# A change to a kernel

A Trainium2 kernel in raw Bass. Each change is traced through the code before it is run; then its result is given, and at the end why.

## The inputs

From the reference program:

~~~python
D_MODEL = 1024
BATCH = 1
SEQ = 256
DEPTH = 1
HEAD_DIM = 64
ROPE_DIM = HEAD_DIM // 4
ROPE_THETA = 500000.0
DIFF_HEADS = 4
DIFF_V_DIM = 2 * HEAD_DIM
NSA_HEADS = 8
NSA_KV_HEADS = 2
NSA_GROUP = NSA_HEADS // NSA_KV_HEADS
N_BRANCH = 3
CMP_BLOCK = 32
CMP_STRIDE = 16
CMP_HIDDEN = 4 * HEAD_DIM
SEL_BLOCK = 64
SEL_TOP_N = 16
WINDOW = 512
D_FF = 2816
Q_BLOCK = 128
SEL_Q_CHUNK = 64
MIX_WIDTH = DIFF_HEADS * DIFF_V_DIM + NSA_HEADS * HEAD_DIM
IN_SIZES = (DIFF_HEADS * 2 * HEAD_DIM, DIFF_HEADS * 2 * HEAD_DIM, DIFF_HEADS * DIFF_V_DIM,
            NSA_HEADS * HEAD_DIM) + (NSA_KV_HEADS * HEAD_DIM,) * 6 + (NSA_HEADS * N_BRANCH,)
IN_WIDTH = sum(IN_SIZES)
EPS = 1e-6
NEG_INF = -1e30
FORCE_SCORE = 1e9
DEPTH_2 = 2
ATTN_HEADS = 16
ATTN_KV_HEADS = 4
ATTN_GROUP = ATTN_HEADS // ATTN_KV_HEADS
ATTN_HEAD_DIM = 64
ATTN_Q_DIM = ATTN_HEADS * ATTN_HEAD_DIM
ATTN_KV_DIM = ATTN_KV_HEADS * ATTN_HEAD_DIM
ATTN_IN_DIM = ATTN_Q_DIM + 2 * ATTN_KV_DIM
WINDOW_2 = 128
def setup_inputs(seed=0):
    out = dict(first_inputs(seed))
    for name, value in second_inputs(seed + 1).items():
        if name != "x":
            out[name + "_2"] = value
    return out
def setup_inputs(seed=0):
    import zlib
    import numpy as np
    out = dict(_drawn_inputs(seed))
    spreads = {}
    factors = {'lambda_k1': 8.0,
     'lambda_q2': 8.0,
     'cmp_pe_k': 8.0,
     'attn_q_gain_2': 7.648,
     'attn_k_gain_2': 8.0,
     'gdn_norm_2': 3.486,
     'ffn_conv_b_2': 5.572,
     'attn_sinks_2': 8.0}
    for name, (base, spread) in spreads.items():
        noise = np.random.default_rng([zlib.crc32(name.encode()), seed]).standard_normal(out[name].shape)
        drawn = base * np.exp(spread * noise) if base else spread * noise
        out[name] = jnp.asarray(drawn.astype(out[name].dtype))
    for name, factor in factors.items():
        out[name] = (out[name] * factor).astype(out[name].dtype)
    return out
~~~

## The kernel

This version passes the check below. Parts that the changes do not touch are left out, as marked.

~~~python
from contextlib import ExitStack
import numpy as _np
import concourse.bass as bass
from concourse import mybir
SEQ, D = 256, 1024
ITEM = 2048
EPS = 1e-6
NEG = -1e30
MIX_Q_ORDER = [0, 4, 1, 5, 2, 6, 3, 7]
ATT_Q_ORDER = [8 * p + 4 * a + j for p in range(2) for j in range(4) for a in range(2)]
ATT_HEADS = [4 * g + h for g in range(4) for h in (0, 2, 1, 3)]
LEVELS = [32, 64]
PARAMS = {"gains": 56, "subln": 1, "gdn_norm": 1, "gdn_conv": 128, "ffn_conv": 144, "ffn_bias": 48, "a_log": 16,
          "dt_bias": 16, "pe": 32, "w2k": 256, "w2v": 128, "lambdas": 256, "qk_gain": 128, "sinks": 16, "small": 448}
CONSTS = {"ident": 128, "causal": 128, "before": 128, "upto": 128, "after": 128, "blocks": 128,
          "neg_eye": 32, "not_below": 32, "cmp_valid": 32, "own_head": 8, "spread": 128, "rope": 32, "inv_freq": 8,
          "ones": 128}
COUNTS = [("ff1", 33), ("mix_in", 15), ("mix_out", 4), ("ff2", 33), ("att_in", 6), ("att_out", 4),
          ("glu1", 36), ("gdn_qkv", 16), ("gdn_z", 8), ("gdn_out", 8), ("glu2", 36)]
FIRST, N_ITEMS = {}, 0
for _name, _n in COUNTS:
    FIRST[_name] = N_ITEMS
    N_ITEMS += _n
FFNS = {"ff1": (22, False, 0), "ff2": (22, False, 22), "glu1": (24, True, 44), "glu2": (24, True, 68)}
TURNS = ["ff1", "mix_out", "att_out", "gdn_out0", "gdn_out1"]
NORMS = ["ff1", "mix_in", "ff2", "att_in", "glu1", "gdn_qkv", "glu2"]
BEHIND = {"ff1": "mix_in", "ff2": "att_in"}
HALVED = ["mix_in", "ff2", "att_in", "glu1", "gdn_qkv", "glu2"]
SCALED_ROWS = ["ff1", "ff2", "glu1", "gdn_qkv", "glu2"]
WHOLE = [(0, 0), (0, 1), (1, 0), (1, 1)]
EARLY = [(0, 0), (1, 0), (0, 1), (1, 1)]
# ... lines 32 to 37 stand in the diff
Z_GATE_AT = [6, 9, 13, 20, 25]
Z_SPLIT_AT = [7, 11, 14, 22, 30]
MIX_ORDER = [9, 0, 1, 2, 3, 11, 12, 13, 14, 4, 5, 6, 7, 8, 10]
ATT_ORDER = [4, 0, 1, 2, 3, 5]
TURN_AT = [3, 4, 5, 6, 10, 11, 12]
def two_blocks(nc, ins, out):
    f32, f32r, bf16 = mybir.dt.float32, mybir.dt.float32r, mybir.dt.bfloat16
    ALU, ACT, AX = mybir.AluOpType, mybir.ActivationFunctionType, mybir.AxisListType
    ctx = ExitStack()
    with ctx:
        def sb(name, shape, dt=f32):
            return ctx.enter_context(nc.sbuf_tensor(name, shape, dt))
        def sem(name):
            return ctx.enter_context(nc.semaphore(name))
        raw = sb("raw", [128, 3, ITEM])
        w_hi = sb("w_hi", [128, 3, ITEM], f32r)
        w_lo = sb("w_lo", [128, 3, ITEM], f32r)
# ... lines 55 to 66 left out
        con = sb("con", [128, sum(CONSTS.values())])
# ... lines 68 to 80 left out
        def C(name):
            return columns(con, CONSTS, name)
# ... lines 83 to 87 left out
        ident = C("ident")
        gains = P("gains").rearrange("p (n k) -> p n k", k=8)
        bank = [ctx.enter_context(nc.psum_tensor(f"bank{i}", [128, 512], f32)) for i in range(8)]
        used = [0]
        def room(*shape):
            n = 1
            for s in shape:
                n *= s
            at = used[0]
            used[0] += n
            assert used[0] <= 15872, used[0]
            flat = arena[:, at:at + n]
            if len(shape) == 1:
                return flat
            names = "abcd"[:len(shape)]
            sizes = {c: s for c, s in zip(names[1:], shape[1:])}
            return flat.rearrange(f"p ({' '.join(names)}) -> p {' '.join(names)}", **sizes)
        used[0] = 0
# ... lines 106 to 111 stand in the diff
        expo = room(3, 512)
        expoT = room(2, 512)
        shared_at = used[0]
        rot = room(4, 224)
        used[0] = shared_at
        v_pad = room(2, 2, 320)
        blockT = expo[:, 0:2, :].rearrange("p a (g c) -> p a g c", g=2)
        hidden = room(4, 32)
        hidden2 = room(4, 32)
        kc_diag = room(2, 16)
        v_cmp = room(128)
        v_diag = room(8, 64)
        cmp_s = room(2, 8, 16)
        mixed = room(1024)
        c_expT = room(2, 128)
        c_sums = expoT
        c_mask = room(2, 16)
        used[0] = 0
        qkv = room(2, 4096)
        qkT = room(16, SEQ)
        g_work = room(5, 512)
# ... lines 133 to 135 left out
        g_spare = room(2, 512)
# ... lines 137 to 198 left out
        par_loaded, con_loaded = sem("par_loaded"), sem("con_loaded")
        post_gain_loaded, stored = sem("post_gain_loaded"), sem("stored")
        w_hi_done, w_lo_done, item_done = sem("w_hi_done"), sem("w_lo_done"), sem("item_done")
        dve_step, act_step, pool_step = sem("dve_step"), sem("act_step"), sem("pool_step")
        x_ready, x_half, y_half = sem("x_ready"), sem("x_half"), sem("y_half")
        squares_ready, variance_ready, rstd_ready = sem("squares_ready"), sem("variance_ready"), sem("rstd_ready")
        rows_ready, turned, turned_hi, turned_lo = sem("rows_ready"), sem("turned"), sem("turned_hi"), sem("turned_lo")
# ... lines 206 to 211 stand in the diff
        setup_hi, setup_done = sem("setup_hi"), sem("setup_done")
        copied = sem("copied")
        keys_zeroed, v_padded = sem("keys_zeroed"), sem("v_padded")
        heads_ready, heads_turned, heads_copied = sem("heads_ready"), sem("heads_turned"), sem("heads_copied")
        head_squares, head_sums, head_normed = sem("head_squares"), sem("head_sums"), sem("head_normed")
        small_product, small_copied = sem("small_product"), sem("small_copied")
# ... lines 218 to 249 left out
        HEADS = {"mix_in": [], "att_in": []}
# ... lines 251 to 262 left out
        UNITS = {name: [n for n, (t, h0, _) in enumerate(groups) if name == "att_in" or h0 >= 4]
# ... lines 264 to 288 left out
        def turn(name):
            return 4 * TURNS.index(name)
        def halves(name, t, k=0):
            return 8 * HALVED.index(name) + 4 * t + k // 2
        def scaled(name, t, h):
            return 4 * SCALED_ROWS.index(name) + 2 * t + h + 1
# ... lines 295 to 315 left out
        def _(sp):
            sp.dma_start(x[:, 0, :], ins["x"][0:128, :]).then_inc(x_loaded[0], 16)
            sp.dma_start(x[:, 1, :], ins["x"][128:256, :]).then_inc(x_loaded[1], 16)
            sp.dma_start(con[:, 0:128], ins["consts"][:, 0:128]).then_inc(con_loaded, 16)
# ... lines 320 to 323 left out
            sp.wait_ge(con_loaded, 16)
            sp.dma_start(con[:, 128:], ins["consts"][:, 128:]).then_inc(con_loaded, 16)
            with sp.Fori(1, N_ITEMS // 3) as r:
                for s in range(3):
                    sp.wait_ge(w_lo_done, 3 * r + s - 2)
                    item = ins["weights"][bass.ds(3 * r + s, 1), :, :]
                    sp.dma_start(raw[:, s, :], item.rearrange("a p n -> p (a n)")).then_inc(slot_loaded[s], 16)
            for i in range(N_ITEMS // 3 * 3, N_ITEMS):
                sp.wait_ge(w_lo_done, i - 2)
# ... lines 333 to 338 left out
        def _(pe):
            def exact(to, w, left, start, stop, moving_w=False):
                w_parts, l_parts = w, left
                pairs = [(w_parts[0], l_parts[0]), (w_parts[0], l_parts[1]), (w_parts[1], l_parts[0])]
                for n, (a, b) in enumerate(pairs):
                    lhsT, rhs = (b, a) if moving_w else (a, b)
                    last = nc.tensor.matmul(to, lhsT, rhs, start=start and n == 0, stop=stop and n == 2)
                return last
            def weights(i, a, b):
                return w_hi[:, i % 3, a:b], w_lo[:, i % 3, a:b]
            def left(k, a=0, b=SEQ):
# ... lines 350 to 359 stand in the diff
                    return nc.tensor.transpose(to, source[:, t, 128 * k:128 * k + 128], ident)
                for t in range(2):
                    for k in range(8):
                        if k % 4 == 0:
                            pe.wait_ge(rows_ready, scaled(name, t, k // 4))
                        last = turn(t, k)
                        if t == 1 and k % 2:
                            last.then_inc(turned, 1)
            def turn_half(name, t):
                if name in RAW_POWERS:
                    pe.wait_ge(x_ready, 2 * NORMS.index(name) + t - 1)
                for k in range(8):
                    if name not in RAW_POWERS and k % 4 == 0:
                        pe.wait_ge(rows_ready, scaled(name, t, k // 4))
                    if t == 1 and k == 4:
                        pe.wait_ge(half_lo, halves(name, 0, 2) + 1)
                    rows = x if name in RAW_POWERS else xn
# ... lines 377 to 382 stand in the diff
                    pe.wait_ge(o_normed, j // 2 + 1)
                else:
                    pe.wait_ge(o_last, 1)
                if j in (4, 5):
                    pe.wait_ge(turned_lo, turn("gdn_out0") + j - 1)
                if j == 3:
# ... lines 389 to 391 left out
                for k in range(2):
                    for t in range(2):
                        rows = slice(2048 + 128 * (2 * j + k), 2176 + 128 * (2 * j + k))
                        last = nc.tensor.transpose(turned_bank(name, at)[:, 256 * k + 128 * t:256 * k + 128 * t + 128],
                                                   qkv[:, t, rows], ident)
                last.then_inc(turned, 1)
# ... lines 398 to 410 stand in the diff
                    to = bank[4 + f % 4]
                    for part in range(2):
# ... lines 413 to 422 stand in the diff
                def down_rows(m, i, t):
                    for h in range(2):
                        for j in range(2):
                            f = 2 * m + j
                            last = exact(bank[2 * t + h][:, :], weights(i, 1024 * j + 512 * h, 1024 * j + 512 * h + 512),
                                         left(8 + f % 4, 128 * t, 128 * t + 128), f == 0, f == n_tiles - 1, True)
# ... lines 429 to 431 left out
                def down(m, i, q):
                    pe.wait_ge(w_lo_done, i + 1 + 6 * q)
# ... lines 434 to 440 left out
                    if name in BEHIND and final:
                        down_rows(m - 1, i - 1, 1).then_inc(item_done, 1)
                    down_rows(m, i, 1).then_inc(item_done, 1)
                ffn_order(pe, name, tile, down)
            def project_small(a, b):
                for kk in range(8):
                    last = exact(bank[7][0:b - a, 0:SEQ], (ws_hi[:, kk, a:b], ws_lo[:, kk, a:b]), left(kk),
                                 kk == 0, kk == 7)
                last.then_inc(small_product, 1)
            def turn_small(n, use):
                pe.wait_ge(small_copied, use + 1)
                for t in range(2):
                    last = nc.tensor.transpose(bank[7][:, 32 * t:32 * t + n], small_T[0:n, 128 * t:128 * t + 128],
                                               ident[0:n, 0:n])
                last.then_inc(gates_ready, 1)
            def project_out(name, behind, halves=1):
                parts = 2 * halves
                def part_rows(h, q, t):
                    i = FIRST[name] + parts * h + q
                    pe.wait_ge(w_lo_done, i + 1)
                    for n in range(4):
                        kk = 4 * q + n
                        if behind in TURNED_EARLY and (h, q, t, n) == (1, parts - 1, 1, 2):
                            turn_half(behind, 0)
                        if h == 0 and halves == 1 and t == 0 and kk % 2 == 0:
                            pe.wait_ge(turned_lo, turn(name) + kk // 2 + 1)
                        if h == 0 and halves == 1 and t == 1 and kk == 0:
                            pe.wait_ge(turned_lo, turn(name) + 3)
                        if h == 0 and halves == 2 and n == 0 and t == 0:
                            pe.wait_ge(turned_lo, turn("gdn_out0") + 2 * q + 2)
                        if q == 0 and halves == 2 and n == 0 and t == 0 and h == 0:
                            pe.wait_ge(r_read_scaled, 4)
                        if q == 0 and halves == 2 and n == 0 and t == 0 and h == 1:
                            pe.wait_ge(r_out_read, 8)
                        last = exact(bank[2 * t + h][:, :], weights(i, 512 * n, 512 * n + 512),
                                     left(kk, 128 * t, 128 * t + 128), kk == 0, kk == 8 * halves - 1, True)
                    return last
                for h in range(2):
                    for q in range(parts - 2 * h):
                        part_rows(h, q, 0)
                        part_rows(h, q, 1).then_inc(item_done, 1)
                        if h == 0 and halves == 2 and q < 2:
                            turn_gated(4 + 2 * q)
                            turn_gated(5 + 2 * q)
                part_rows(1, parts - 2, 0)
                part_rows(1, parts - 1, 0).then_inc(y_done, 1)
                part_rows(1, parts - 2, 1).then_inc(item_done, 1)
                part_rows(1, parts - 1, 1).then_inc(item_done, 1)
            def turn_heads(layer, b, to):
# ... lines 490 to 494 left out
                for j in range(2):
                    for t in range(2):
                        at = 128 * (2 * block + j)
                        last = nc.tensor.transpose(bank[to[b % len(to)]][:, 256 * j + 128 * t:256 * j + 128 * t + 128],
                                                   proj[:, t, at:at + 128], ident)
                last.then_inc(heads_turned, 1)
            def project_rows(i, n, t):
                for kk in range(8):
                    last = exact(bank[4 + n % 3][:, 256 * t:256 * t + 256],
                                 weights(i, 256 * kk, 256 * kk + 256), left(kk, 128 * t, 128 * t + 128),
                                 kk == 0, kk == 7, True)
                return last
            def project_block(i, n, count_before):
                pe.wait_ge(w_lo_done, i + 1)
# ... lines 509 to 511 left out
                last.then_inc(item_done, 1)
            def project_early(name, n, t):
                i = FIRST[name] + n
                pe.wait_ge(w_lo_done, i + 1)
                for kk in range(8):
                    if n == 0 and kk % 2 == 0:
                        pe.wait_ge(half_lo, halves(name, t, kk) + 1)
                    last = exact(bank[4 + n % 3][:, 256 * t:256 * t + 256],
                                 weights(i, 256 * kk, 256 * kk + 256), left(kk, 128 * t, 128 * t + 128),
                                 kk == 0, kk == 7, True)
                if t == 1:
                    last.then_inc(item_done, 1)
            def first_rows(name):
                turn_half(name, 0)
                project_early(name, 0, 0)
                project_early(name, 1, 0)
                turn_half(name, 1)
                project_early(name, 2, 0)
            def scores(layer, n):
# ... lines 531 to 538 left out
                for c in range(count):
                    q, k, half_of, _, _, _ = HEADS[layer][h0 + c]
# ... lines 541 to 545 left out
            def attention(layer):
                groups, base, units, u_base = GROUPS[layer], GROUPS_BEFORE[layer], UNITS[layer], UNITS_BEFORE[layer]
                def turn_expo(u):
# ... lines 549 to 552 left out
                    for b in range(4):
                        last = nc.tensor.transpose(bank[6][:, 128 * b:128 * b + 128],
                                                   expo[:, n % 3, 128 * b:128 * b + 128], ident)
                    last.then_inc(expo_turned, 1)
                def values(u):
                    t, h0, count = groups[units[u]]
                    pe.wait_ge(expoT_ready, u_base + u + 1)
                    if layer == "mix_in" and h0 < 8:
                        for c in range(count):
                            _, _, _, v, _, head = HEADS[layer][h0 + c]
# ... lines 563 to 572 left out
                    for c in range(0, count, 2):
                        _, _, _, v, b, head = HEADS[layer][h0 + c]
# ... lines 575 to 586 left out
                for n in range(len(groups)):
# ... lines 588 to 595 left out
                    if layer == "mix_in" and n == 14:
                        for t in range(2):
                            pe.wait_ge(diff_normed, t + 1)
                        for j in range(2):
                            for k in (2 * j, 2 * j + 1):
                                for t in range(2):
                                    at = 256 * (k % 2) + 128 * t
                                    last = nc.tensor.transpose(bank[j][:, at:at + 128],
                                                               xn[:, t, 128 * k:128 * k + 128], ident)
                            last.then_inc(diff_turned, 1)
                values(len(units) - 1)
            def mixer_projection():
                first_rows("mix_in")
                for p, b in enumerate(MIX_ORDER):
# ... lines 610 to 612 left out
                    elif p == 14:
                        pe.wait_ge(heads_copied, 7)
                        scores("mix_in", 0)
                        pe.wait_ge(w_lo_done, i + 1)
# ... lines 617 to 619 left out
                        project_rows(i, 10, 1).then_inc(item_done, 1)
                    elif b < 11:
                        project_block(i, projections(p), 0)
                    else:
                        kv, part = (b - 11) // 2, (b - 11) % 2
                        pe.wait_ge(w_lo_done, i + 1)
                        pe.wait_ge(c_blocks, kv + 1)
                        for k in range(8):
                            last = exact(bank[kv][0:30, 0:256], weights(i, 256 * k, 256 * k + 256),
                                         (c_block(hT_hi, kv)[:, 8 * part + k, 0:30],
                                          c_block(hT_lo, kv)[:, 8 * part + k, 0:30]),
                                         part == 0 and k == 0, part == 1 and k == 7, True)
                        last.then_inc(item_done, 1)
                    if p == 1:
                        project_small(0, 24)
                        pe.wait_ge(c_twice, 1)
                        for kv in range(2):
                            for g in range(2):
                                for t in range(2):
                                    at = 512 * t + 256 * kv + 128 * g
                                    last = nc.tensor.transpose(
                                        bank[kv][:, 256 * g + 128 * t:256 * g + 128 * t + 128],
                                        mixed[:, at:at + 128], ident)
# ... lines 643 to 647 left out
                    if p in TURN_AT:
                        turn_heads("mix_in", TURN_AT.index(p), [7])
                    if p == 9:
                        pe.wait_ge(c_rows, 2)
                        for kv in range(2):
                            for h in range(2):
                                at = 512 + 256 * kv + 128 * h
                                last = nc.tensor.transpose(bank[2][:, 64 * kv + 32 * h:64 * kv + 32 * h + 30],
                                                           mixed[0:30, at:at + 128], ident[0:30, 0:30])
# ... lines 657 to 672 left out
                    if p == 14:
                        for t in range(2):
                            pe.wait_ge(c_probs, t + 1)
                            last = nc.tensor.transpose(bank[2][:, 128 * t:128 * t + 128],
                                                       cmp_s[:, t].rearrange("p h c -> p (h c)"), ident)
# ... lines 678 to 698 left out
            def attention_projection():
# ... lines 700 to 707 left out
                pe.wait_ge(w_lo_done, i + 1)
# ... lines 709 to 711 left out
                project_rows(i, 5, 1).then_inc(item_done, 1)
# ... lines 713 to 722 left out
            def z_part(n):
                for c in range(z_chunks[0], z_chunks[0] + n):
                    i, t, kk = c // 16, c % 16 // 8, c % 8
                    if c % 16 == 0:
                        pe.wait_ge(w_lo_done, FIRST["gdn_z"] + i + 1)
# ... lines 728 to 731 left out
                    last = exact(bank[3 + 4 * (i % 2)][:, 256 * t:256 * t + 256],
                                 weights(FIRST["gdn_z"] + i, 256 * kk, 256 * kk + 256),
                                 left(kk, 128 * t, 128 * t + 128), kk == 0, kk == 7, True)
                    if c % 16 == 15:
                        last.then_inc(item_done, 1)
                z_chunks[0] += n
            def convolved():
                def rows(j):
# ... lines 740 to 742 left out
                    for t in range(2):
                        for n in range(2):
                            last = nc.tensor.transpose(bank[j % 3][:, 256 * t + 128 * n:256 * t + 128 * n + 128],
                                                       g_conv[j % 3][:, 256 * n + 128 * t:256 * n + 128 * t + 128],
                                                       ident)
                    last.then_inc(g_rows_turned, 1)
                def back(j):
# ... lines 750 to 752 left out
                    for n in range(2):
                        for t in range(2):
                            at = 128 * (2 * j + n)
                            last = nc.tensor.transpose(
                                bank[3 + 4 * (j % 2)][:, 256 * n + 128 * t:256 * n + 128 * t + 128],
                                qkv[:, t, at:at + 128], ident)
                    last.then_inc(g_qk_turned, 1)
                def block_args():
                    pe.wait_ge(g_qk_copied, 8)
                    pe.wait_ge(a_masks, 1)
                    for t in range(2):
# ... lines 764 to 767 left out
                        nc.tensor.matmul(to[:, :], ident, spread(decay_sum[:, t, :], 32), start=False, stop=True)\
# ... lines 769 to 775 left out
                                rows_of = qkT[:, 8 + k, at:at + 32]
                                last = nc.tensor.matmul(bank[5][32 * q:32 * q + 32, 256 * t + 32 * k:256 * t + 32 * k + 32],
                                                        rows_of, rows_of, start=True, stop=True)
                    last.then_inc(a_grams, 1)
                def channels(k):
                    pe.wait_ge(w_lo_done, FIRST["gdn_qkv"] + k + 1)
                    if k >= 3:
# ... lines 783 to 801 stand in the diff
                        pe.wait_ge(g_decay, 1)
                        for t in range(2):
                            nc.tensor.matmul(bank[7][:, 16 * t:16 * t + 16], C("upto"), decay[:, t, :],
                                             start=True, stop=True)
                        nc.tensor.matmul(bank[7][:, 32:48], C("ones"), decay[:, 0, :], start=True, stop=True)\
                            .then_inc(g_sums, 1)
                    if k >= 2:
# ... lines 809 to 985 left out
            pe.wait_ge(con_loaded, 16)
# ... lines 987 to 990 left out
            project_out("mix_out", "ff2")
            ffn("ff2")
            attention_projection()
            attention("att_in")
            project_out("att_out", "glu1")
            ffn("glu1")
# ... lines 997 to 1006 left out
            project_out("gdn_out", "glu2", 2)
            ffn("glu2")
        @block.scalar
        def _(act):
# ... lines 1011 to 1015 left out
            def split(i, r=0):
                if i >= N_ITEMS:
                    return
                act.wait_ge(slot_loaded[i % 3], 16 * (i // 3 + 1) + 16 * r)
                if i >= 3:
                    act.wait_ge(item_done, i - 2 + 3 * r)
                nc.scalar.activation(w_hi[:, i % 3, :], raw[:, i % 3, :], ACT.Copy).then_inc(w_hi_done, 1)
            def turn_out(name, scale, banks=range(4)):
                hi = hT_hi if name == "gdn_out1" else aT_hi
                for j in banks:
# ... lines 1026 to 1034 left out
                    for k in range(0, 2, step):
                        last = nc.scalar.activation(
                            hi[:, 2 * j + k:2 * j + k + step, :].rearrange("p a c -> p (a c)"),
                            source[:, 256 * k:256 * (k + step)], ACT.Copy, scale=scale(2 * j + k))
                    last.then_inc(turned_hi, 1)
            def norm_squares(name):
                n = NORMS.index(name)
# ... lines 1042 to 1048 left out
            def pre_norm(name):
                norm_squares(name)
                n = NORMS.index(name)
# ... lines 1052 to 1059 left out
            def ffn(name):
                n_tiles, conv, f0 = FFNS[name]
                if name not in HALVED:
                    pre_norm(name)
                def tile(f, i, q):
                    gate = bank[4 + f % 4][:, 0:256]
                    act.wait_ge(item_done, i + 1 + 6 * q)
                    tanh_of = gate
                    if conv:
                        tap = P("ffn_conv")[:, 72 * (name == "glu2"):72 * (name == "glu2") + 72]
                        bias = P("ffn_bias")[:, 24 * (name == "glu2"):24 * (name == "glu2") + 24]
# ... lines 1071 to 1081 left out
                    nc.scalar.activation(hT_hi[:, f % 4, :], f_hid[:, f % 2, :], ACT.Copy).then_inc(hid_hi, 1)
# ... lines 1083 to 1092 left out
            def results_done(name, t):
                if t == 0:
                    act.wait_ge(y_done, RESULTS.index(name) + 1)
                else:
                    act.wait_ge(item_done, FIRST[name] + dict(COUNTS)[name])
# ... lines 1098 to 1102 left out
            def turn_half(name, t, tiles=range(8)):
                n = NORMS.index(name)
                for k in tiles:
                    if k % 2 == 0:
                        act.wait_ge(half_turned, halves(name, t, k) + 1)
                    last = nc.scalar.activation(aT_hi[:, k, 128 * t:128 * t + 128], half_bank(t, k), ACT.Copy,
                                                scale=gains[:, n, k:k + 1])
                    if k % 2:
                        last.then_inc(half_hi, 1)
            def row_squares(name, t):
                act.wait_ge(x_ready, 2 * NORMS.index(name) + t - 1)
                nc.scalar.activation(xn[:, t, :], x[:, t, :], ACT.Square, accum_out=sumsq[:, t:t + 1])\
                    .then_inc(squares_ready, 1)
            def into_halves(result, name):
                post_squares(result, (0,))
                split(FIRST[name] + 1)
                turn_half(name, 0)
                post_squares(result, (1,))
                split(FIRST[name] + 2)
                turn_half(name, 1)
                row_squares(name, 0)
                row_squares(name, 1)
            def half_squares(name, t, h):
                if h == 0:
                    act.wait_ge(x_half, 2 * HALF_ADDED.index(name) + t + 1)
                else:
                    act.wait_ge(x_ready, 2 * NORMS.index(name) + t - 1)
# ... lines 1130 to 1132 left out
            def result_squares(name, t, h):
                if h == 0:
                    act.wait_ge(item_done, FIRST[name] + 2)
                else:
                    results_done(name, t)
                nc.scalar.activation(xn[:, t, 512 * h:512 * h + 512], bank[2 * t + h][:, :], ACT.Square,
                                     accum_out=sumsq[:, 2 * t + h:2 * t + h + 1]).then_inc(y_squares, 1)
            def normed_halves(result, name):
                result_squares(result, 0, 0)
                result_squares(result, 1, 0)
# ... lines 1143 to 1156 stand in the diff
                if name != "gdn_qkv":
                    split(FIRST[name] + 1)
                before = 2 if name == "gdn_qkv" else 8
                turn_half(name, 0, range(before))
# ... lines 1161 to 1166 stand in the diff
                act.wait_ge(rstd_ready, RAW_POWERS[layer])
                for t in range(2):
                    last = nc.scalar.activation(proj[:, t, 256 * block:256 * block + 256],
                                                bank[4 + n % 3][:, 256 * t:256 * t + 256], ACT.Copy,
                                                scale=row_rstd[:, t:t + 1])
                last.then_inc(copied, 1)
            def copy_heads(layer, b, banks):
# ... lines 1174 to 1180 left out
                else:
                    at = 2 * ATT_ORDER[b] if layer == "att_in" else 2 * b if b < 2 else 2 * b - 4
                    nc.scalar.activation(heads[:, at:at + 2, :], source, ACT.Copy, scale=scales[b])\
# ... lines 1184 to 1186 left out
                nc.scalar.activation(to[0][0:64], source[0:64], ACT.Copy, scale=scales[b])
                nc.scalar.activation(to[1][64:128], source[64:128], ACT.Copy, scale=scales[b])\
                    .then_inc(heads_copied, 1)
            def mixer_projection():
                for p, b in enumerate(MIX_ORDER):
# ... lines 1192 to 1198 left out
                    if p == 1:
                        for kv in range(2):
                            act.wait_ge(c_turned, kv + 1)
                            rows = bank[kv][:, :].rearrange("p (g c) -> p g c", g=2)
                            nc.scalar.activation(blockT[0:64, kv, :, :], rows[0:64, :, :], ACT.Copy)
                            nc.scalar.activation(blockT[64:128, kv, :, 0:255], rows[64:128, :, 1:256], ACT.Copy)\
# ... lines 1205 to 1212 left out
                    if p in TURN_AT:
                        copy_heads("mix_in", TURN_AT.index(p), [7])
# ... lines 1215 to 1265 left out
            def attention(layer):
                groups, base, units, u_base = GROUPS[layer], GROUPS_BEFORE[layer], UNITS[layer], UNITS_BEFORE[layer]
                exponentials(layer, 2)
                for n in range(len(groups)):
                    if n in units:
                        u = units.index(n)
# ... lines 1272 to 1274 left out
                        nc.scalar.activation(expoT[:, u % 2, :], bank[6][:, :], ACT.Copy)\
# ... lines 1276 to 1282 left out
            def convolved():
                taps = P("gdn_conv").rearrange("p (f t) -> p f t", t=4)
                for k in range(16):
                    act.wait_ge(item_done, FIRST["gdn_qkv"] + k + 1)
                    if k >= 3:
                        act.wait_ge(g_rows_turned, k - 2)
                    for n in range(2):
                        last = nc.scalar.activation(g_conv[k % 3][:, 256 * n:256 * n + 256],
                                                    bank[4 + k % 3][:, 256 * n:256 * n + 256], ACT.Copy,
                                                    scale=taps[:, 2 * k + n, 3:4])
                    last.then_inc(g_scaled, 1)
                    split(FIRST["gdn_qkv"] + k + 3)
# ... lines 1295 to 1318 left out
            def rows_out(j):
                act.wait_ge(g_rows_turned, j + 1)
                nc.scalar.activation(qkv[:, :, 256 * j:256 * j + 256],
                                     bank[j % 3][:, :].rearrange("p (t c) -> p t c", t=2), ACT.Copy, scale=0.5)\
# ... lines 1323 to 1329 left out
            def heads_back(j):
                act.wait_ge(g_qk_turned, j + 1)
                nc.scalar.activation(qkT[:, 2 * j:2 * j + 2, :],
                                     bank[3 + 4 * (j % 2)][:, :].rearrange("p (j c) -> p j c", j=2), ACT.Copy)\
# ... lines 1334 to 1340 left out
            def z_gate(i):
                act.wait_ge(item_done, FIRST["gdn_z"] + i + 1)
# ... lines 1343 to 1357 left out
            def prod_32(b, t):
                act.wait_ge(d_prod, 4 * b + t + 1)
                for a in (32, 96):
                    last = nc.scalar.activation(prod[t][0][a:a + 32, 0:128], bank[4 * t][a:a + 32, 0:128], ACT.Copy)
                last.then_inc(d_prod_copied, 1)
            def prod_64(b, t):
                act.wait_ge(d_prod, 4 * b + 2 + t + 1)
                nc.scalar.activation(prod[t][1][64:128, 0:256], bank[4 * t][64:128, 0:256], ACT.Copy)\
                    .then_inc(d_prod_copied, 1)
            def new_out(b, t):
# ... lines 1368 to 1370 left out
                nc.scalar.activation(recurrent(b)[0][t], bank[2 + 4 * t][:, :], ACT.Copy).then_inc(r_new_copied, 1)
            def state_out(b):
# ... lines 1373 to 1375 left out
                nc.scalar.activation(recurrent(b)[1], bank[3][:, :], ACT.Copy).then_inc(r_state_copied, 1)
# ... lines 1377 to 1405 left out
            def set_up():
                act.wait_ge(par_loaded, 32)
                nc.scalar.activation(ws_hi[:, :, :], P("small").rearrange("p (k c) -> p k c", c=56), ACT.Copy)\
# ... lines 1409 to 1422 left out
            normed_halves("mix_out", "ff2")
            ffn("ff2")
            into_halves("ff2", "att_in")
# ... lines 1426 to 1430 left out
            plain_halves("glu1")
            ffn("glu1")
            plain_halves("gdn_qkv")
# ... lines 1434 to 1451 left out
            plain_halves("glu2")
            ffn("glu2")
        @block.gpsimd
        def _(pool):
# ... lines 1456 to 1544 left out
            nc.gpsimd.tensor_copy(masks[:, 1, :].rearrange("p (h c) -> p h c", h=4), spread(C("after"), 4, 1))
# ... lines 1546 to 1577 left out
        def _(dve):
# ... lines 1579 to 1583 left out
            def split(i, r=0):
                if i >= N_ITEMS:
                    return
                dve.wait_ge(w_hi_done, i + 1 + 3 * r)
                nc.vector.tensor_tensor(w_lo[:, i % 3, :], raw[:, i % 3, :], w_hi[:, i % 3, :].bitcast(f32),
                                        ALU.subtract).then_inc(w_lo_done, 1)
# ... lines 1590 to 1594 left out
            def turn_out(name, scale, banks=range(4)):
                n = TURNS.index(name)
                hi, lo = (hT_hi, hT_lo) if name == "gdn_out1" else (aT_hi, aT_lo)
                for j in banks:
# ... lines 1599 to 1607 left out
                    last.then_inc(turned_lo, 1)
            def pre_norm(name):
                n = NORMS.index(name)
# ... lines 1611 to 1655 left out
            def row_mean(name, t):
                before, order = ROW_SQUARES[name]
                dve.wait_ge(squares_ready, before + order.index((t, 0)) + 1)
                mean(t, 1.0 / D)
            def row_variance(name, t):
                before, order = ROW_SQUARES[name]
                dve.wait_ge(squares_ready, before + order.index((t, 1)) + 1)
# ... lines 1663 to 1669 left out
            def normed_halves(name):
# ... lines 1671 to 1674 left out
                def add(t, h):
                    dve.wait_ge(y_scaled, 2 + EARLY.index((t, h)) + 1)
# ... lines 1677 to 1686 left out
                root = variance(0, 1.0 / D)
                weigh(0, 1)
                dve.wait_ge(rstd_ready, root)
                add(0, 0)
                add(0, 1)
                row_mean(name, 0)
                scale_rows(0, row_variance(name, 0))
# ... lines 1694 to 1703 stand in the diff
                scale_rows(1, root)
                turn_half(name, 0, range(6, 8))
                turn_half(name, 1)
                split(FIRST[name] + 1)
                split(FIRST[name] + 2)
            def add_result(name, t, h):
                if h == 0 and name in FFNS:
                    dve.wait_ge(y_half, 2 * (name == "glu2") + t + 1)
                elif h == 0:
                    dve.wait_ge(item_done, FIRST[name] + dict(COUNTS)[name] // 2)
                elif t == 0:
                    dve.wait_ge(y_done, RESULTS.index(name) + 1)
                else:
                    dve.wait_ge(item_done, FIRST[name] + dict(COUNTS)[name])
# ... lines 1718 to 1720 left out
            def plain_halves(result, name):
                if result in FFNS:
# ... lines 1723 to 1730 left out
                    turn_half(name, 0, range(2))
                    root = row_variance(name, 1)
                    turn_half(name, 0, range(2, 4))
                    scale_rows(1, root)
                    turn_half(name, 0, range(4, 8))
                else:
# ... lines 1737 to 1743 left out
                    turn_half(name, 0, range(4))
                    add_result(result, 1, 1)
                    turn_half(name, 0, range(4, 6))
                    root = row_variance(name, 1)
                    turn_half(name, 0, range(6, 8))
                    scale_rows(1, root)
                turn_half(name, 1)
                split(FIRST[name] + 1)
                split(FIRST[name] + 2)
            def turn_half(name, t, tiles=range(8)):
                n = NORMS.index(name)
                for k in tiles:
                    if k % 2 == 0:
                        dve.wait_ge(half_hi, halves(name, t, k) + 1)
                    rows = slice(128 * t, 128 * t + 128)
                    last = nc.vector.scalar_tensor_tensor(aT_lo[:, k, rows], half_bank(t, k), gains[:, n, k:k + 1],
                                                          aT_hi[:, k, rows].bitcast(f32), ALU.mult, ALU.subtract)
                    if k % 2:
                        last.then_inc(half_lo, 1)
            def into_halves(name, norm, factor):
                n = NORMS.index(name)
                add_normed(norm, factor, 0)
                split(FIRST[name] + 1)
                turn_half(name, 0)
                add_normed(norm, factor, 1)
                split(FIRST[name] + 2)
                turn_half(name, 1)
# ... lines 1771 to 1777 left out
            def ffn(name):
                n_tiles, conv, f0 = FFNS[name]
                if name not in HALVED:
                    pre_norm(name)
                tap = P("ffn_conv")[:, 72 * (name == "glu2"):72 * (name == "glu2") + 72]
# ... lines 1783 to 1808 left out
                def down(m, i, q):
                    if m < n_tiles // 2 - 1 - (name in BEHIND or name == "glu1"):
                        split(i + 3, 2 * q)
                ffn_order(dve, name, tile, down)
            def rope(b, cos, sin):
# ... lines 1814 to 1816 left out
                parts = [rot[:, a, at:at + 64].rearrange("p (t h d) -> p t h d", t=2, d=8) for a in range(4)]
                cos, sin = spread(cos, 4, 2), spread(sin, 4, 2)
                for to, a, c in zip(parts, (x1, x2, x2, x1), (cos, sin, cos, sin)):
                    last = nc.vector.tensor_tensor(to, a, c, ALU.mult)
                link(last)
                nc.vector.tensor_tensor(x1, parts[0], parts[1], ALU.subtract)
                nc.vector.tensor_tensor(x2, parts[2], parts[3], ALU.add).then_inc(heads_ready, 1)
            def mixer_projection():
                table = C("rope").rearrange("p (f t c) -> p f t c", f=2, t=2)
                for p, b in enumerate(MIX_ORDER):
# ... lines 1827 to 1862 left out
                    if p in (6, 8):
                        kv = (p - 6) // 2
                        dve.wait_ge(item_done, FIRST["mix_in"] + p + 1)
# ... lines 1866 to 1904 left out
            def split_half(i, h):
# ... lines 1906 to 1908 left out
                last = nc.vector.tensor_tensor(w_lo[:, i % 3, c], raw[:, i % 3, c], w_hi[:, i % 3, c].bitcast(f32),
                                               ALU.subtract)
                if h == 1:
                    last.then_inc(w_lo_done, 1)
# ... lines 1913 to 1976 left out
            def compressed_blocks():
                pe_terms = P("pe").rearrange("p (v l) -> p v l", v=2)
                for kv in range(2):
                    dve.wait_ge(c_copied, kv + 1)
                    sums = c_sums[:, kv, :].rearrange("p (l c) -> p l c", c=32)
                    for g in range(2):
                        view = blockT[:, kv, g, :].rearrange("p (c l) -> p l c", l=16)[:, 0:16:2, :]
                        for part in range(2):
                            term = spread(pe_terms[:, kv, 8 * part:8 * part + 8], 15)
                            last = nc.vector.tensor_tensor(sums[:, 8 * part:8 * part + 8, 15 * g:15 * g + 15],
                                                           view[:, :, part:part + 15], term, ALU.add)
# ... lines 1988 to 2024 left out
            def convolved():
                taps = P("gdn_conv").rearrange("p (f t) -> p f t", t=4)
                for k in range(16):
# ... lines 2028 to 2038 left out
                    split(FIRST["gdn_qkv"] + k + 3)
# ... lines 2040 to 2060 left out
            def solve_blocks():
# ... lines 2062 to 2072 left out
                for j in range(1, 31):
# ... lines 2074 to 2078 left out
                    if j in Z_GATE_AT:
                        z_gate(Z_GATE_AT.index(j))
                    if j == 30:
                        z_gate(5)
                    if j in Z_SPLIT_AT:
                        split(FIRST["gdn_z"] + 3 + Z_SPLIT_AT.index(j))
# ... lines 2085 to 2223 left out
            def set_up():
# ... lines 2225 to 2227 left out
                dve.wait_ge(con_loaded, 32)
                link(nc.vector.memset(masks[:, :, :], 0.0))
                nc.vector.tensor_copy(ident_b[:, :], ident)
# ... lines 2231 to 2234 left out
                        nc.vector.tensor_copy(rows[:, :, 0, :], spread(C("before"), 2, 1))
# ... lines 2236 to 2251 left out
                for part in (6.28125, 0.0019350051879882812, 3.019916e-07):
                    link(nc.vector.scalar_tensor_tensor(rest, trig[:, 3, :], -part, rest, ALU.mult, ALU.add))
# ... lines 2254 to 2263 left out
            dve.wait_ge(con_loaded, 16)
# ... lines 2265 to 2273 left out
            normed_halves("ff2")
            ffn("ff2")
# ... lines 2276 to 2282 left out
            plain_halves("att_out", "glu1")
            ffn("glu1")
            plain_halves("glu1", "gdn_qkv")
# ... lines 2286 to 2303 left out
            plain_halves("gdn_out", "glu2")
            ffn("glu2")
            for t, h in WHOLE:
                add_result("glu2", t, h)
# ... lines 2308 to 2384 left out
def _constants():
# ... lines 2386 to 2392 left out
    c = {
        "ident": f(i == j),
# ... lines 2395 to 2431 left out
~~~

## The check

Each version is built for the chip and then run in the instruction-level simulator with its race detector on. The run must end, and the outputs must be finite and agree with the reference within bounds. A version can fail by a data race, a semaphore race, a deadlock, NaN or inf, wrong values, a read of memory that it has not written, or a refusal by the build. The simulator fills memory that was never written with NaN and refuses most reads of bytes that still belong to an earlier tile.

## Change 1, to the kernel above

~~~diff
--- before.py
+++ after.py
@@ -32,6 +32,7 @@
 ROW_SQUARES = {"ff2": (4, WHOLE), "glu1": (10, EARLY), "gdn_qkv": (14, WHOLE), "glu2": (18, EARLY)}
 SQUARES_BEFORE = {"ff1": 0, "mix_in": 2, "att_in": 8}
 TURNED_EARLY = {"glu1": "att_out", "glu2": "gdn_out"}
+FLIPPED = ["ff2", "glu1", "gdn_qkv", "glu2"]
 HALF_ADDED = ["ff2", "glu1", "gdn_qkv", "glu2"]
 RAW_POWERS = {"mix_in": 6, "att_in": 16}
 RESULTS = ["ff1", "mix_out", "ff2", "att_out", "glu1", "gdn_out", "glu2"]
@@ -106,6 +107,8 @@
         f_gate = room(2, SEQ)
         f_tanh = room(2, SEQ)
         f_hid = room(2, SEQ)
+        used[0] = 15360
+        flip = room(512)
         used[0] = 0
         proj = room(2, 2816)
         heads = room(12, SEQ)
@@ -206,6 +209,7 @@
         gate_scaled, gate_conv, gate_tanh = sem("gate_scaled"), sem("gate_conv"), sem("gate_tanh")
         hid_ready, hid_hi, hid_lo = sem("hid_ready"), sem("hid_hi"), sem("hid_lo")
         y_done = sem("y_done")
+        flipped, flip_copied = sem("flipped"), sem("flip_copied")
         y_scaled, gate_rows = sem("y_scaled"), sem("gate_rows")
         half_turned, half_hi, half_lo = sem("half_turned"), sem("half_hi"), sem("half_lo")
         y_squares, conv_step, silu_step = sem("y_squares"), sem("conv_step"), sem("silu_step")
@@ -350,10 +354,6 @@
                 if k >= 8:
                     return hT_hi[:, k - 8, a:b], hT_lo[:, k - 8, a:b]
                 return aT_hi[:, k, a:b], aT_lo[:, k, a:b]
-            def keep_clock(to, n):
-                pe.wait_ge(con_loaded, 32)
-                for _ in range(n):
-                    nc.tensor.matmul(to[:, :], ident, con[:, 0:512], start=True, stop=True)
             def turn_rows(name, source):
                 def turn(t, k):
                     to = turned_bank(name, k // 2)[:, 256 * (k % 2) + 128 * t:256 * (k % 2) + 128 * t + 128]
@@ -377,6 +377,34 @@
                     last = nc.tensor.transpose(half_bank(t, k), rows[:, t, 128 * k:128 * k + 128], ident)
                     if k % 2:
                         last.then_inc(half_turned, 1)
+            def flipped_rows(name, t):
+                i = FIRST[name]
+                pe.wait_ge(w_lo_done, i + 1)
+                parts = [w[:, i % 3, :] for w in (w_hi, w_lo)]
+                if name == "gdn_qkv":
+                    parts = [w.rearrange("p (k g c) -> p k g c", k=8, g=2) for w in parts]
+                else:
+                    parts = [w.rearrange("p (g k c) -> p k g c", g=2, k=8) for w in parts]
+                to = bank[4][:, 256 * t:256 * t + 256].rearrange("p (g c) -> p g c", g=2)
+                for k in range(8):
+                    if k % 2 == 0:
+                        pe.wait_ge(half_lo, halves(name, t, k) + 1)
+                    last = exact(to, [w[:, k] for w in parts], left(k, 128 * t, 128 * t + 128), k == 0, k == 7, True)
+                if t == 1:
+                    last.then_inc(flipped, 1)
+            def flip_back(name):
+                pe.wait_ge(flip_copied, FLIPPED.index(name) + 1)
+                for g in range(2):
+                    for t in range(2):
+                        last = nc.tensor.transpose(bank[4][:, 256 * g + 128 * t:256 * g + 128 * t + 128],
+                                                   flip[:, 256 * t + 128 * g:256 * t + 128 * g + 128], ident)
+                last.then_inc(item_done, 1)
+            def halves_flipped(name):
+                if name not in TURNED_EARLY:
+                    turn_half(name, 0)
+                flipped_rows(name, 0)
+                turn_half(name, 1)
+                flipped_rows(name, 1)
             def turn_gated(j):
                 name, at = ("gdn_out0", j) if j < 4 else ("gdn_out1", j - 4)
                 if j < 6:
@@ -398,13 +426,12 @@
             def ffn(name):
                 n_tiles, conv, f0 = FFNS[name]
                 if name in HALVED:
-                    if name not in TURNED_EARLY:
-                        turn_half(name, 0)
-                    keep_clock(bank[4], 4 if name == "ff2" else 2)
-                    turn_half(name, 1)
+                    halves_flipped(name)
                 else:
                     turn_rows(name, xn)
                 def tile(f, i, q):
+                    if f == 0 and name in HALVED:
+                        return
                     pe.wait_ge(w_lo_done, i + 1 + 6 * q)
                     if f0 + f >= 4:
                         pe.wait_ge(hid_ready, f0 + f - 3 + 4 * q)
@@ -413,10 +440,9 @@
                         for k in range(8):
                             at = 1024 * part + 128 * k
                             if f == 0 and part == 0 and k % 2 == 0:
-                                if name in HALVED:
-                                    pe.wait_ge(half_lo, halves(name, 1, k) + 1)
-                                else:
-                                    pe.wait_ge(turned_lo, turn(name) + k // 2 + 1)
+                                pe.wait_ge(turned_lo, turn(name) + k // 2 + 1)
+                            if f == 1 and part == 1 and k == 0 and name in HALVED:
+                                flip_back(name)
                             last = exact(to[:, 256 * part:256 * part + 256], weights(i, at, at + 128), left(k),
                                          k == 0, k == 7)
                     last.then_inc(item_done, 1)
@@ -783,19 +809,17 @@
                         pe.wait_ge(g_conv_ready, k - 2)
                     for n in range(2):
                         for kk in range(8):
-                            if k == 0 and n == 0 and kk % 2 == 0:
-                                pe.wait_ge(half_lo, halves("gdn_qkv", 1, kk) + 1)
                             at = 256 * kk + 128 * n
                             last = exact(bank[4 + k % 3][:, 256 * n:256 * n + 256],
                                          weights(FIRST["gdn_qkv"] + k, at, at + 128), left(kk), kk == 0, kk == 7)
                     last.then_inc(item_done, 1)
-                turn_half("gdn_qkv", 0)
-                keep_clock(bank[4], 1)
-                turn_half("gdn_qkv", 1)
+                halves_flipped("gdn_qkv")
                 for k in range(16):
-                    channels(k)
                     if k == 0:
                         project_small(24, 56)
+                        flip_back("gdn_qkv")
+                    else:
+                        channels(k)
                     if k == 1:
                         turn_small(32, 1)
                     if k == 3:
@@ -1143,14 +1167,18 @@
                 result_squares(result, 0, 1)
                 half_squares(name, 0, 0)
                 half_squares(name, 0, 1)
+                split(FIRST[name] + 1)
                 result_squares(result, 1, 1)
                 turn_half(name, 0, range(6))
                 half_squares(name, 1, 0)
                 half_squares(name, 1, 1)
                 turn_half(name, 0, range(6, 8))
                 turn_half(name, 1)
-                split(FIRST[name] + 1)
+                copy_flipped(name)
                 split(FIRST[name] + 2)
+            def copy_flipped(name):
+                act.wait_ge(flipped, FLIPPED.index(name) + 1)
+                nc.scalar.activation(flip, bank[4][:, :], ACT.Copy).then_inc(flip_copied, 1)
             def plain_halves(name):
                 for t, h in ROW_SQUARES[name][1][:3]:
                     half_squares(name, t, h)
@@ -1161,6 +1189,7 @@
                 half_squares(name, 1, 1)
                 turn_half(name, 0, range(before, 8))
                 turn_half(name, 1)
+                copy_flipped(name)
                 split(FIRST[name] + 2)
             def copy_block(layer, i, n, block):
                 act.wait_ge(item_done, i + 1)
@@ -1694,10 +1723,11 @@
                 dve.wait_ge(y_squares, 8)
                 root = variance(1, 1.0 / D)
                 weigh(1, 1)
+                turn_half(name, 0, range(2))
                 dve.wait_ge(rstd_ready, root)
                 add(1, 0)
                 add(1, 1)
-                turn_half(name, 0, range(4))
+                turn_half(name, 0, range(2, 4))
                 row_mean(name, 1)
                 root = row_variance(name, 1)
                 turn_half(name, 0, range(4, 6))
~~~

### Trace

1. Hunks in order.
 - `FLIPPED` gives each of four norms an index 0 to 3.
 - `flip` is 512 arena columns, 15360 to 15872.
 - New semaphores: `flipped`, `flip_copied`.
 - `keep_clock` goes, with its `con_loaded` 32 wait and its writes to bank 4.
 - PE gains `flipped_rows`, `flip_back`, `halves_flipped`.
 - `ffn` on PE: tile 0 returns early for a halved norm, and tile 1 calls `flip_back` between its parts.
 - GDN: `channels(0)` becomes `project_small` then `flip_back`.
 - ACT: `split(FIRST+1)` moves up in `normed_halves`; `copy_flipped` precedes `split(FIRST+2)`.
 - DVE: two tiles of `turn_half` move above `dve.wait_ge(rstd_ready, root)`.

2. Space. 15360+512 = 15872, and the assertion allows 15872. The attention layout is proj 5632, heads 3072 (8704), expo 1536 (10240), expoT 1024 (11264), v_pad 1280 (12544), two hiddens 256 (12800), kc_diag 32, v_cmp 128, v_diag 512, cmp_s 256, mixed 1024 (14752), c_expT 256, c_mask 32: 15040. No overlap there. The ffn buffers end at 1536. In the GDN layout, qkv 8192 + qkT 4096 + g_work 2560 = 14848, and `g_spare = room(2, 512)` reaches 15872, so its second half is `flip`. Lines 133 to 135 can therefore take no further room.

3. Does `g_spare` collide with `flip`? For gdn_qkv, ACT writes `flip` before its `convolved`, and PE reads it in `flip_back`, which then increments `item_done`. The printed convolution work on ACT starts at `act.wait_ge(item_done, FIRST["gdn_qkv"] + k + 1)`, after that read. For glu2 the copy follows the whole of gdn_out, whose input came from the recurrence. The accesses to `g_spare` themselves are not printed, so this closes only on printed order.

4. Layout of the product. For an ffn the old address is 1024*part + 128*k, matched by `"p (g k c) -> p k g c"`; for GDN it is 256*kk + 128*n, matched by `"p (k g c) -> p k g c"`. With `moving_w=True`, the stationary operand is 128 by 128 activations and the moving one is [128, 2, 128]; the output is 256 fp32 columns of bank 4. k=0 starts and k=7 stops. For t=0 columns 0:256 fill, for t=1 columns 256:512. The second start clears the bank's bits, but the first group has finished and its data stay, as the Trainium skill's PSUM page states (bits are cleared, not data).

5. The way back. `flip[:, 256*t + 128*g ...]` holds tokens by channels; its transpose lands at 256*g + 128*t, which is channels by tokens, exactly where tile 0 (bank 4+0) and `channels(0)` (bank 4, 256*n) used to put it. `flip`, `ident` and the bank are all fp32, so transpose operands are consistent. ACT reads PSUM and writes SBUF, which is legal, and all 512 columns are written beforehand.

6. Ordering on bank 4 and `flip`. PE increments `flipped` on the last t=1 matmul; ACT waits `FLIPPED.index(name) + 1`, copies, and increments `flip_copied`; PE waits for it before overwriting bank 4. For glu2 the values are 4 and 4. The next norm's copy into `flip` waits on a `flipped` that PE issues after the previous `flip_back`. Matmul completions are in program order on PE. Could `half_bank` be bank 4? The old `keep_clock` overwrote bank 4 after `turn_half(name, 0)` without waiting for its readers, and `first_rows` keeps a projection there across `turn_half(name, 1)`. The shared helper therefore cannot use it in either half.

7. Waits that disappeared. Tile 0 waited for `half_lo` of t=1 at every pair; `flipped_rows` waits for all four pairs of both t, so `left(k)` over 256 columns is ready for tile 1 and `project_small`. The latter also writes bank 7 only after the same readers of the halves. Tile 0's `w_lo_done` wait is in `flipped_rows`. Its `hid_ready` wait concerned tiles of the previous ffn, finished long before. ff1 is not in `HALVED` and keeps its `turned_lo` waits.

8. Does the lost `con_loaded` 32 wait leave `C("upto")` and `C("ones")` unordered on PE? DVE's `set_up` has `dve.wait_ge(con_loaded, 32)` before the GDN layer, and PE waits on DVE's `half_lo` and others, then `g_decay`. The order holds through DVE.

9. Deadlock, ff2. PE: `turn_half` 0 needs `rows_ready` from `scale_rows(0, ...)`, which precedes the moved lines. ACT issues `result_squares(1, 1)` (so `y_squares` reaches 8), then turns 0 to 5; DVE's moved `turn_half(name, 0, range(2))` needs only the first pair of these. ACT's `half_squares(1, 0)` comes after and needs DVE's adds, which need no later ACT step visible. PE then finishes `flipped_rows(0)` on DVE's tiles 6 and 7, issued after `scale_rows(1, root)`. `turn_half` 1 follows on PE, ACT, DVE; then `flipped`, copy. No cycle.

10. Weight slots. ACT `split(FIRST+1)` waits `item_done` FIRST-1, which PE reaches inside `project_out` without ACT's later work, since ff2 is not in `TURNED_EARLY`. `split(FIRST+2)` waits for FIRST items, all earlier ones. `split(FIRST+3)` waits FIRST+1, which `flip_back` gives. `flip_back` sits in tile 1, which needs item FIRST+1, split by DVE at the end of its halves without `flip_copied`. Item FIRST must be split by DVE before FIRST+1, and the printed tails of the halves hold no such call, so it precedes the `turn_half` calls PE now depends on. `flip_back` increments before tile 1, so `item_done` keeps its order.

11. Is tile 0 or 1 inside the rolled loop with `q`? `ffn_order` is not printed. The static tests `f0 + f >= 4` and `f == 0` already require the first tiles to be unrolled.

12. GDN trips. k=0: product from `flipped_rows`, then `project_small`, `flip_back`, `item_done` FIRST+1. k=1: `channels(1)` in bank 5. k=3: bank 4 again, guarded by `g_conv_ready` 1. k=15 is unchanged.

13. Weighing: no fault follows from the printed lines. The riskiest new access is `flip` over `g_spare`, closed by `flip_back` ending in `last.then_inc(item_done, 1)` ahead of the convolution. The unseen `g_spare` users and any unseen `keep_clock` call remain the doubt. The forecast is a pass.

Verdict before the run: it passes the check (chance of passing: 82 in 100).

### Result

The version passed the check. It also gave the right result on a Trainium2 chip.

## Why change 1 passed

A near version failed with a data race:

~~~text
PsumBankConflict: PSUM bank conflict (core 0): PE WRITE(bank4) and the earlier Activation READ(bank4) both use PSUM bank 4, partitions 0-31, and nothing orders them: the earlier instruction is Activation instruction #269 and engine PE is only synchronized with Activation instructions through #262.
Prior Instruction I-7682 : ACT Activation wait:S[flipped]>=1 out=[dt.float32@arena_set+15360:[[15872, 128], [1, 256]]] in=[dt.float32@bank4_set:[[512, 128], [1, 256]], 0, 1, 0] func=ActivationFunctionType.Copy  update:S[flip_copied]++1
[cut]
~~~

From that version to this one:

~~~diff
--- before.py
+++ after.py
@@ -391,7 +391,8 @@
                         pe.wait_ge(half_lo, halves(name, t, k) + 1)
                     last = exact(to, [w[:, k] for w in parts], left(k, 128 * t, 128 * t + 128), k == 0, k == 7, True)
-                last.then_inc(flipped, 1)
+                if t == 1:
+                    last.then_inc(flipped, 1)
             def flip_back(name):
-                pe.wait_ge(flip_copied, 2 * FLIPPED.index(name) + 2)
+                pe.wait_ge(flip_copied, FLIPPED.index(name) + 1)
                 for g in range(2):
                     for t in range(2):
@@ -1177,8 +1178,6 @@
                 split(FIRST[name] + 2)
             def copy_flipped(name):
-                for t in range(2):
-                    act.wait_ge(flipped, 2 * FLIPPED.index(name) + t + 1)
-                    nc.scalar.activation(flip[:, 256 * t:256 * t + 256], bank[4][:, 256 * t:256 * t + 256], ACT.Copy)\
-                        .then_inc(flip_copied, 1)
+                act.wait_ge(flipped, FLIPPED.index(name) + 1)
+                nc.scalar.activation(flip, bank[4][:, :], ACT.Copy).then_inc(flip_copied, 1)
             def plain_halves(name):
                 for t, h in ROW_SQUARES[name][1][:3]:
@@ -1191,6 +1190,4 @@
                 turn_half(name, 0, range(before, 8))
                 turn_half(name, 1)
-                if name == "gdn_qkv":
-                    split(FIRST[name] + 1)
                 copy_flipped(name)
                 split(FIRST[name] + 2)
~~~

The riskiest place is bank 4, where the product's two row halves sit side by side: t=0 in columns 0:256, t=1 in 256:512. ACT must not read that bank while PE still writes it.

The line that keeps this right is `if t == 1:` before `last.then_inc(flipped, 1)`. ACT's one copy, behind `act.wait_ge(flipped, FLIPPED.index(name) + 1)`, starts only after the last product. PE writes the bank again only after `pe.wait_ge(flip_copied, FLIPPED.index(name) + 1)` in `flip_back`.

The near version incremented `flipped` after each half, and ACT copied half by half. Its first copy could start while `flipped_rows(name, 1)` wrote the other columns. The message fits: the earlier instruction I-7682 waits for `S[flipped]>=1`, reads 256 columns of bank 4 and writes at arena offset 15360. The PE write is not named, but it must be a t=1 product, since `flip_back`, and with it every later PE write, waited for both copies.

The rule is on the Trainium skill's PSUM page and in the message: two engines may not use one bank and quadrant at once, even at disjoint columns. This version passed on the chip; no chip run of the near version is shown.

The trace in hindsight. Step 6 decided it: `flipped` rises on the last t=1 matmul, ACT copies, and PE waits for `flip_copied` before writing bank 4 again. Step 4 adds that the second start clears bits and not the first half's data.

Steps 3, 8, 9, 10 and 11 rest partly on left-out lines: the users of `g_spare`, the place of the `set_up` call, the body of `add`, the split of item FIRST, and `ffn_order`. ACT's split of gdn_qkv's item FIRST+1 is not printed either, and step 10 does not mention it.

The pass settles both doubts of step 13: no remaining `keep_clock` call broke the build, and no race on `flip` was reported.

To carry over. When a product is built in two halves of one PSUM bank and quadrant and another engine copies it out, check that the copy is signalled only after the last write there, or that each later write waits for the copy, because disjoint columns do not separate the engines.
